# A change to a kernel

A Trainium2 kernel in Tile. Each change is traced through the code before it is run; then its result is given, and at the end why.

## The inputs

From the reference program:

~~~python
D_MODEL = 1024
BATCH = 1
SEQ = 512
DEPTH = 2
N_BRANCH = 4
BRANCH_WIDTH = 256
HEAD_DIM = 64
N_HEADS = BRANCH_WIDTH // HEAD_DIM
MLA_Q_RANK = 256
MLA_KV_RANK = 128
MLA_NOPE_DIM = 64
MLA_ROPE_DIM = 32
MLA_V_DIM = BRANCH_WIDTH // N_HEADS
ROPE_BASE = 10000.0
CONV_CH = BRANCH_WIDTH
CONV_WIDTH = 31
FORGET_BIAS_INIT = 3.0
Q_BLOCK = 128
N_GROUPS = 4
EXPERTS_PER_GROUP = 8
N_EXPERTS = N_GROUPS * EXPERTS_PER_GROUP
TOP_K = 2
EXPERT_FF = 256
ROW_BLOCK = 128
NORM_EPS = 1e-5
IN_SPLITS = (MLA_Q_RANK, MLA_KV_RANK, MLA_ROPE_DIM, 3 * BRANCH_WIDTH, 2 * CONV_CH, 3 * BRANCH_WIDTH, N_HEADS, N_BRANCH * D_MODEL)
N_IN = sum(IN_SPLITS)
kernel_name = 'hybrid_mla_stickbreak_conformer_fox_hiermoe'
~~~

The reference program's inputs, by name, type and shape:

~~~text
x: float32 [1, 512, 1024]
positions: int32 [1, 512]
w_in: float32 [2, 1024, 6564]
b_gate: float32 [2, 4096]
b_forget: float32 [2, 4]
mla_q_norm: float32 [2, 256]
mla_kv_norm: float32 [2, 128]
mla_w_uq: float32 [2, 256, 384]
mla_w_ukv: float32 [2, 128, 512]
conv_w: float32 [2, 31, 256]
conv_b: float32 [2, 256]
conv_ln_g: float32 [2, 256]
conv_ln_b: float32 [2, 256]
w_branch: float32 [2, 4, 256, 1024]
w_o: float32 [2, 1024, 1024]
ln1_g: float32 [2, 1024]
ln1_b: float32 [2, 1024]
w_router_group: float32 [2, 1024, 4]
b_router_group: float32 [2, 4]
w_router_expert: float32 [2, 1024, 32]
b_router_expert: float32 [2, 32]
w_exp_gate: float32 [2, 32, 1024, 256]
w_exp_up: float32 [2, 32, 1024, 256]
w_exp_down: float32 [2, 32, 256, 1024]
ln2_g: float32 [2, 1024]
ln2_b: float32 [2, 1024]
~~~

## The kernel

This version passes the check below. Parts that the changes do not touch are left out, as marked.

~~~python
from contextlib import ExitStack
import ml_dtypes
import numpy as np
import concourse.bass as bass
import concourse.tile as tile
from concourse import mybir
from concourse._compat import with_exitstack
F32 = mybir.dt.float32
F32R = mybir.dt.float32r
BF = mybir.dt.bfloat16
I32 = mybir.dt.int32
U32 = mybir.dt.uint32
AF = mybir.ActivationFunctionType
OP = mybir.AluOpType
# ... lines 15 to 18 left out
L = 2
S = 512
D = 1024
KD = D // 128
# ... lines 23 to 25 left out
NE = 32
SLOTS = 1024
CAP = 128
HALF = 64
LEAD, WIDE = 4, 4
UNITS = (NE - WIDE) // 2 + WIDE
OVER = 16
NO_ROW = 2048.0
BOUND = "offsets follow from counts of the router's choices, which add up to the number of slots"
C_ID, C_SUF, C_STRICT, C_STEP, C_PRE, C_MISC = 0, 128, 256, 384, 896, 928
# ... lines 36 to 46 left out
class Op:
    def __init__(self, f=None, h=None, l=None):
        self.f, self.h, self.l = f, h, l
# ... lines 50 to 52 left out
def consts_array():
# ... lines 54 to 75 left out
    key = np.where(e < LEAD, 2.0 ** 20 * (LEAD - e), 0) + NE - 1 - e
    c[:, C_KEY:C_KEY + NE] = key
    c[:NE, C_KEYC] = key
    c[:, C_WIN:C_WIN + 4] = CAP * np.arange(4)
    c[:, C_UNIT:C_UNIT + UNITS + OVER] = CAP * np.arange(UNITS + OVER)
# ... lines 81 to 89 left out
def mixer_moe_kernel(ctx: ExitStack, tc: tile.TileContext, a, out, dbg=None):
    nc = tc.nc
    PE, ACT, DVE, POOL, SP = nc.tensor, nc.scalar, nc.vector, nc.gpsimd, nc.sync
    consts = ctx.enter_context(tc.tile_pool(name="consts", bufs=1))
    small = ctx.enter_context(tc.tile_pool(name="small", bufs=2))
    ps = ctx.enter_context(tc.tile_pool(name="ps", bufs=2, space=PSUM))
    dram = ctx.enter_context(tc.tile_pool(name="dram", bufs=1, space=DRAM))
    MR, HLB, UB = 2, 4, 28
    ER, ER2 = 11, 4
    N_T0 = 42
    LOADS = {4: ("x1",), 3: ("x1", "nxt"), 2: ("nxt", "ln")}
    LOADS_END = {4: ("x1",), 3: ("x1",), 2: ("ln",)}
    FILL, ROPE_AT = "kqag", 5
    ONACT, DVE_STATS = (), ((0,), (3,))
    HOT = POOL
    assert UNITS + OVER <= C_ROW - C_UNIT
    order = mybir.DependencyInfo(mybir.DependencyClass.NoSync, mybir.DependencyReason.DATA)
    table = dict(pre=None, users=[])
    def act(out_, in_, func, **kw):
        inst = ACT.activation(out_, in_, func, **kw)
        if func not in (AF.Copy, AF.Identity, AF.Abs, AF.Square):
            if table["pre"] is not None:
                tc.add_manual_dep(inst.ins, table["pre"].ins.name, order, reason="activation table")
            table["users"].append(inst)
# ... lines 114 to 123 left out
    def mm(o, x, y, start, stop):
        if x.h is not None and y.h is not None:
# ... lines 126 to 130 left out
    def group(o, pairs):
        for i, (x, y) in enumerate(pairs):
# ... lines 133 to 140 left out
        return ps.tile([128, 512], F32, name="ps_" + tag, tag=tag, bufs=bufs)
    def ps_mm():
        return pbank("mm", 3)
    def ps_s():
        return pbank("s", 2)
    def ps_t():
        return pbank("t", 1)
    def ps_p():
        return pbank("p", 1)
    def ps_y():
        return pbank("y", 1)
    class Ring:
        def __init__(self, first, n):
            self.parts, self.at = [(first, n)], 0
        def more(self, pl, n):
            assert self.at <= self.parts[0][1]
            self.parts.append((pl, n))
        def last(self, shape, name):
            pl, n = self.parts[0]
            return pl.tile(shape, F32, name=name, tag="er0", bufs=n)
        def tile(self, shape, name):
            at = self.at % sum(n for _, n in self.parts)
            self.at += 1
            for i, (pl, n) in enumerate(self.parts):
                if at < n:
                    return pl.tile(shape, F32, name=name, tag="er%d" % i, bufs=n)
                at -= n
    class Stream:
        def __init__(self, pl, tag, bufs, width):
            self.pl, self.tag, self.bufs, self.width = pl, tag, bufs, width
            self.todo, self.have, self.issued, self.limit, self.queue = [], [], 0, 1 << 30, SP
        def add(self, src):
            self.todo.append(src)
        def buffer(self):
            return self.pl.tile([128, self.width], F32, name=self.tag, tag=self.tag, bufs=self.bufs)
        def fill(self):
            while self.todo and len(self.have) < self.bufs - 1 and self.issued < self.limit:
                self.issued += 1
                src = self.todo.pop(0)
                if callable(src):
                    src = src()
                n = src.shape[-1]
                r = self.buffer()
                self.queue.dma_start(r[:, :n], src)
                self.have.append(r[:, :n])
        def get(self):
            self.fill()
            r = self.have.pop(0)
            self.fill()
            return r
    def split_chunk(pl, src, width, bufs):
        n = src.shape[-1]
        h = pl.tile([128, width], F32R, name="wh", tag="wh", bufs=bufs)
        l = pl.tile([128, width], F32R, name="wl", tag="wl", bufs=bufs)
        split(h[:, :n], l[:, :n], src)
        return h[:, :n], l[:, :n]
    def split_group(pl, raw, c):
        nk = raw.shape[-1] // c // 2
# ... lines 199 to 232 left out
    raws.limit = 1
# ... lines 234 to 243 left out
    raws.limit = 1 << 30
# ... lines 245 to 249 left out
    bfc = consts.tile([128, 5, 128], BF, name="bfc")
    SP.dma_start(bfc, a["consts_bf"])
    id_b, caus_b, diag_b, pre_b = (bfc[:, j] for j in range(4))
    suf_r = consts.tile([128, 128], F32R, name="suf_r")
    act(suf_r, neg_suf, AF.Copy)
    ones_b = consts.tile([128, 128], BF, name="ones_b")
# ... lines 256 to 261 left out
    x1_dram = dram.tile([S, D], F32, name="x1_dram")
# ... lines 263 to 265 left out
    def mixer(l, wpool_, wts, raws, xpool, xh, xl, par, ready):
        X = Op(h=xh, l=xl)
# ... lines 268 to 322 left out
        def pv(py, hh, kt, v, h, t, first, last):
            PE.matmul(py[hh * 64:hh * 64 + 64, kt * 128:], v_get(v, kt, h), t, start=first, stop=last,
                      skip_group_check=True)
# ... lines 326 to 348 left out
        class sticks:
            def __init__(self, v):
                self.v, self.items = v, [(h, kt) for h in range(4) for kt in (3, 2, 1, 0)]
                self.pz, self.e, self.hl, self.at, self.acc, self.py = {}, {}, {}, {}, {}, {}
# ... lines 353 to 531 left out
        def ev_sbk(c, p):
            sbl.append(ap.tile([128, S], F32R, name="sbl", tag="u", bufs=UB))
# ... lines 534 to 681 left out
        class projection:
            def __init__(self, evac, c=256, widths=(128, 128)):
                self.evac, self.c, self.widths, self.w = evac, c, widths, []
# ... lines 685 to 718 left out
        at = max(at_k + 6, 10)
# ... lines 720 to 722 left out
        at = max(at + 1, at_q + 6)
# ... lines 724 to 727 left out
        with tc.manual_schedule():
            use_table("natural_log_exp_and_others")
            table["pre"] = None
            for i in range(max(20, at)):
                z, u = divmod(i, 4)
                first, loads = [], mid[i]
# ... lines 734 to 783 left out
        R = routing(rp)
        xsrc = a["x"] if l == 0 else x_dram
        r = []
        for t in range(4):
            r.append(rp.tile([128, D], F32, name="r", bufs=4))
# ... lines 789 to 797 left out
        wf = rp.tile([128, KD, 36], F32, name="wf")
        ws = rp.tile([128, 2, 36], F32, name="ws")
        st, mv, pw, pc, pl, xt = {}, {}, {}, {}, {}, {}
        def evac(t, hf, p):
            rv = r[t][:, hf * 512:(hf + 1) * 512]
            DVE.scalar_tensor_tensor(rv, rv, ALPHA, p, op0=OP.mult, op1=OP.add)
            if hf == 0:
                st[t] = small.tile([128, 2, 6], F32, name="st", bufs=4)
# ... lines 806 to 818 left out
        def columns(t):
            pc[t] = [ps_y(), ps_mm()] if t % 2 else [ps_s(), ps_s()]
            for k in range(KD):
                PE.transpose(pc[t][k // 4][:, k % 4 * 128:k % 4 * 128 + 128], r[t][:, k * 128:(k + 1) * 128], ident)
        def scaled(t):
            xt[t] = rp.tile([128, KD, 128], F32, name="xt", bufs=2)
            for k in range(KD):
                pk, gk, bk = (pc[t][k // 4][:, k % 4 * 128:k % 4 * 128 + 128], par[:, P_L1G + k:P_L1G + k + 1],
                              par[:, P_L1B + k:P_L1B + k + 1])
                if t == 3 and k < 4:
                    DVE.tensor_scalar(xt[t][:, k], pk, gk, bk, op0=OP.mult, op1=OP.add)
                else:
                    act(xt[t][:, k], pk, AF.Identity, scale=gk, bias=bk)
        def router(t):
            pl[t] = ps_t()
            for k in range(KD):
                PE.matmul(pl[t][:, :36], xt[t][:, k], wr[:, k], start=k == 0, stop=k == KD - 1)
        def logits(t):
            DVE.tensor_tensor(R.lg[:, t, :36], pl[t][:, :36], br, op=OP.add)
        def affine(t, eng=POOL, queue=POOL):
            eng.tensor_tensor(r[t], r[t], lng, op=OP.mult)
            eng.tensor_tensor(r[t], r[t], lnb, op=OP.add)
            queue.dma_start(x1_dram[t * 128:(t + 1) * 128], r[t])
        def fold_norm():
            for q, at in ((1, P_L1B), (0, P_L1G)):
                DVE.tensor_tensor(wf, wr, bc(par[:, at:at + KD, None], [128, KD, 36]), op=OP.mult)
                DVE.tensor_reduce(ws[:, q], wf.rearrange("p k n -> p n k"), axis=AX.X, op=OP.add)
        def fold_sums():
            p = ps_p()
            PE.matmul(p[:, :72], ones_n, ws.rearrange("p q n -> p (q n)"), start=True, stop=True)
            DVE.tensor_copy(ws[:, 0], p[:, :36])
            DVE.tensor_tensor(ws[:, 1], br, p[:, 36:72], op=OP.subtract)
# ... lines 851 to 865 stand in the diff
            act(m[:, 2:3], m[:, 1:2], AF.Sqrt, bias=eps_t)
            DVE.reciprocal(m[:, 2:3], m[:, 2:3])
        def raw_logits(t):
            lg = R.lg[:, t, :36]
            DVE.scalar_tensor_tensor(lg, ws[:, 0], mv[t][:, 0:1], pl[t][:, :36], op0=OP.mult, op1=OP.add)
            DVE.scalar_tensor_tensor(lg, lg, mv[t][:, 2:3], ws[:, 1], op0=OP.mult, op1=OP.add)
        def raw_affine(t):
            m, lo, hi = mv[t], slice(0, 512), slice(512, 1024)
            DVE.scalar_tensor_tensor(m[:, 3:4], m[:, 0:1], -1.0, m[:, 2:3], op0=OP.mult, op1=OP.mult)
            DVE.scalar_tensor_tensor(r[t][:, lo], r[t][:, lo], m[:, 0:1], lng[:, lo], op0=OP.subtract, op1=OP.mult)
            DVE.scalar_tensor_tensor(r[t][:, lo], r[t][:, lo], m[:, 2:3], lnb[:, lo], op0=OP.mult, op1=OP.add)
# ... lines 877 to 883 stand in the diff
        for q in range(2):
            raw = raws.get()
            for c in range(2):
                wo.append(wo_chunk(wts, HLB, raw[:, c * 1024:(c + 1) * 1024]))
        for t in range(4):
            evac(t, 0, po[t])
        project(0, 0, KD)
        normalize(0)
        fold_norm()
        project(1, 0, KD)
# ... lines 894 to 901 left out
        project(2, 4, KD)
        router(0)
# ... lines 904 to 906 left out
        logits(0)
        R.choose(0)
        columns(2)
        affine(2)
        scaled(2)
# ... lines 912 to 921 stand in the diff
        R.ep = ep
        ring = Ring(ep, ER)
        est = Stream(ep, "er", ER + ER2 - 1, 2048)
        est.buffer = lambda: ring.tile([128, 2048], "er")
        gs = []
        for n in range(2):
            g = ring.tile([128, 2, D], "g")
            DVE.memset(g[:, 0, :1], 0.0)
            gs += [g[:, 0], g[:, 1]]
        for e in range(0, LEAD, 2):
            for c in range(2):
                for j in range(2):
# ... lines 934 to 955 stand in the diff
    def bc(x, shape):
        return x.to_broadcast(shape)
    class routing:
        def __init__(self, rp):
            U = lambda name, shape, dt=F32: rp.tile([128] + list(shape), dt, name=name)
            T = lambda name, shape, dt=F32: small.tile([128] + list(shape), dt, name=name, bufs=1)
            self.lg = T("lg", [4, 40])
            DVE.memset(self.lg[:, :, 36:], NEG)
            self.g8, self.e8 = T("g8", [4, 8]), T("e8", [4, 8])
            self.gi, self.ei = U("gi", [4, 8], U32), U("ei", [4, 8], U32)
            self.gsel, self.ml = U("gsel", [4, 4]), U("ml", [2, NE])
# ... lines 967 to 972 stand in the diff
            for t in ts:
                DVE.max(self.g8[:, t], lg[:, t, 32:])
            for t in ts:
                DVE.max_index(self.gi[:, t], self.g8[:, t], lg[:, t, 32:])
            for t in ts:
                DVE.tensor_tensor(self.gsel[:, t], num4, bc(self.gi[:, t, 0:1], [128, 4]), op=OP.not_equal)
            for t in ts:
                DVE.scalar_tensor_tensor(self.ml[:, t % 2].rearrange("p (g j) -> p g j", j=8),
                                         bc(self.gsel[:, t, :, None], [128, 4, 8]), NEG,
                                         lg[:, t, :32].rearrange("p (g j) -> p g j", j=8), op0=OP.mult, op1=OP.add)
            for t in ts:
                DVE.max(self.e8[:, t], self.ml[:, t % 2])
            for t in ts:
                DVE.max_index(self.ei[:, t], self.e8[:, t], self.ml[:, t % 2])
            n, w = len(ts), slice(ts[0], ts[-1] + 1)
            for dst, op in ((self.oo, OP.is_equal), (self.lt, OP.is_gt)):
                DVE.tensor_tensor(dst[:, :, w], bc(num32[:, None, None], [128, 2, n, NE]),
                                  bc(self.ei[:, w, 0:2, None], [128, n, 2, NE]).rearrange("p t q e -> p q t e"), op=op)
            for q, src in enumerate((self.oo, self.lt)):
                DVE.tensor_tensor(self.ob[:, q, w], src[:, 0, w], src[:, 1, w], op=OP.add)
        def count(self, t):
            ob = self.ob[:, 0, t]
            if t == 0:
                self.pr = ps_p()
            prv = self.pr[:, :128].rearrange("p (t e) -> p t e", e=NE)
            PE.matmul(prv[:, t], pre_b, ob, start=t == 0, stop=False, skip_group_check=True)
# ... lines 999 to 1004 stand in the diff
            pc = self.pc = ps_y()[:, :128]
            for t in range(4):
                PE.matmul(pc[:32], self.ob[:, 0, t], ones_b, start=t == 0, stop=t == 3)
        def slots(self, rp, scratch):
            T = lambda name, shape, dt=F32: rp.tile([128] + list(shape), dt, name=name)
            num8 = cst[:, C_MISC + 4:C_MISC + 12]
            tokid = cst[:, C_MISC + 56:C_MISC + 64].rearrange("p (w t) -> p w t", t=4)
# ... lines 1012 to 1018 stand in the diff
            PE.matmul(pst[:, 32:64], cnb[:32], ident[:32, :32], start=True, stop=True)
            prod = scratch[:, :8 * NE].rearrange("p (q t e) -> p q t e", t=4, e=NE)
            DVE.tensor_tensor(prod, self.oo, bc(prv[:, None], [128, 2, 4, NE]), op=OP.mult)
            slot = T("slot", [2, 4])
            DVE.tensor_reduce(slot, prod, axis=AX.X, op=OP.add)
            hi = T("hi", [2, 4, 1])
            DVE.tensor_scalar(hi[:, :, :, 0], slot, 63.5, TO_128, op0=OP.subtract, op1=OP.add)
            low = T("low", [2, 4])
            DVE.scalar_tensor_tensor(low, hi[:, :, :, 0], TO_128, slot, op0=OP.subtract, op1=OP.subtract)
            hone = T("hone", [2, 4, 8])
            DVE.scalar_tensor_tensor(hone.rearrange("p q t h -> p (q t) h"),
                                     bc(hi.rearrange("p q t o -> p (q t) o"), [128, 8, 8]), TO_128,
                                     bc(num8[:, None, :], [128, 8, 8]), op0=OP.subtract, op1=OP.is_equal)
            hval = T("hval", [2, 4, 2, 8], BF)
# ... lines 1033 to 1039 stand in the diff
                    for w in range(2):
                        PE.matmul(pt_[:, :8], rone[:, q, t], hval[:, q, t, w], start=q + t + w == 0,
                                  stop=q + t + w == 5)
            toki = small.tile([128, 8], I32, name="toki")
            DVE.tensor_copy(toki, pt_[:, :8])
            self.pst = pst
            self.prs = self.ep.tile([128, 4, NE], F32, name="prs", bufs=1)
            ACT.copy(self.prs, prv)
            self.oos = self.ep.tile([128, 2, 4, NE], BF, name="oos", bufs=1)
            DVE.tensor_copy(self.oos, self.oo)
            return toki
        def plan(self):
            T = lambda name, n: self.kp.tile([128, n], F32, name=name, bufs=1)
            tb, c = self.tb, self.cnb[:NE, 0:1]
            off_r, cnt_r = tb[:NE, 0], tb[:NE, 1]
            io = cst[:NE, C_MISC + 16:C_MISC + 48]
            col = T("plan", 16)[:NE]
            rank, full, cap, base, off, exc, nwin, ovw, end, ecol = (col[:, j:j + 1] for j in range(10))
            vb = col[:, 10:11]
            rows = col[:, 11:14]
            m32 = T("m32", NE)[:NE]
            key = T("key", NE)[:NE]
            keyc = T("keyc", 1)[:NE]
# ... lines 1063 to 1065 left out
            DVE.tensor_reduce(rank, m32, axis=AX.X, op=OP.add)
            perm = T("perm", NE)[:NE]
            DVE.tensor_scalar(perm, io, rank, None, op0=OP.is_equal)
            DVE.tensor_tensor(m32, cnt_r, neg_suf[:NE, :NE], op=OP.mult)
            DVE.tensor_reduce(off, m32, axis=AX.X, op=OP.add)
            DVE.scalar_tensor_tensor(off, off, -1.0, c, op0=OP.mult, op1=OP.subtract)
            DVE.tensor_scalar(base, rank, float(LEAD), 0.0, op0=OP.subtract, op1=OP.max)
            DVE.tensor_scalar(full, base, float(WIDE), float(HALF), op0=OP.min, op1=OP.mult)
            DVE.scalar_tensor_tensor(base, rank, float(HALF), full, op0=OP.mult, op1=OP.add)
            DVE.tensor_scalar(cap, rank, float(LEAD), float(HALF), op0=OP.is_ge, op1=OP.mult)
            DVE.tensor_scalar(full, rank, float(LEAD + WIDE), None, op0=OP.is_lt)
            DVE.tensor_tensor(cap, cap, full, op=OP.mult)
            DVE.tensor_scalar(cap, cap, float(HALF), None, op0=OP.add)
            DVE.tensor_tensor(exc, c, cap, op=OP.subtract)
            w4 = T("w4", 4)[:NE]
            DVE.tensor_scalar(w4, cst[:NE, C_WIN:C_WIN + 4], exc, None, op0=OP.is_lt)
            DVE.tensor_reduce(nwin, w4, axis=AX.X, op=OP.add)
            DVE.tensor_copy(ecol, cst[:NE, C_MISC + 56:C_MISC + 57])
            p = ps_t()
            PE.matmul(p[:NE, 128:129], cst[:NE, C_PRE:C_PRE + NE], nwin, start=True, stop=True)
            PE.matmul(p[0:1, 0:NE], ecol, perm, start=True, stop=True)
# ... lines 1087 to 1092 stand in the diff
            DVE.tensor_scalar(s2, io[:, :OVER], end, None, op0=OP.is_lt)
            DVE.tensor_tensor(sel, sel, s2, op=OP.mult)
            DVE.tensor_tensor(rows[:, 1:2], off, cap, op=OP.add)
            DVE.scalar_tensor_tensor(vb, ovw, -float(CAP), rows[:, 1:2], op0=OP.mult, op1=OP.add)
            DVE.tensor_tensor(rows[:, 0:1], base, off, op=OP.subtract)
            DVE.tensor_tensor(rows[:, 2:3], cap, base, op=OP.add)
            DVE.scalar_tensor_tensor(rows[:, 2:3], ovw, float(CAP), rows[:, 2:3], op0=OP.mult, op1=OP.subtract)
            DVE.tensor_scalar(rows[:, 2:3], rows[:, 2:3], float(UNITS * CAP), None, op0=OP.add)
            dg = self.kp.tile([128, 3, NE], F32, name="dg", bufs=1)[:NE]
            for k in range(3):
                DVE.tensor_scalar(dg[:, k], ident[:NE, :NE], rows[:, k:k + 1], -1.0, op0=OP.mult, op1=OP.mult)
            p = ps_t()
            PE.matmul(p[0:1, 0:OVER], ecol, sel, start=True, stop=True)
# ... lines 1106 to 1121 stand in the diff
            DVE.tensor_tensor(o, o, row(2), op=OP.mult)
            DVE.tensor_tensor(q, self.prs, row(0), op=OP.add)
            DVE.tensor_tensor(o, o, q, op=OP.add)
            prod = T("rowp", [2, 4, NE])
            DVE.tensor_tensor(prod, self.oos, bc(o[:, None], [128, 2, 4, NE]), op=OP.mult)
            row8 = T("row8", [2, 4])
            DVE.tensor_reduce(row8, prod, axis=AX.X, op=OP.add)
            n = UNITS + OVER
            hi, low = T("rhi", [8, 1]), T("rlow", [8])
            r8 = row8.rearrange("p q t -> p (q t)")
            DVE.tensor_scalar(hi[:, :, 0], r8, 63.5, TO_128, op0=OP.subtract, op1=OP.add)
            DVE.scalar_tensor_tensor(low, hi[:, :, 0], TO_128, r8, op0=OP.subtract, op1=OP.subtract)
            hone = T("rhone", [8, n], BF)
            DVE.scalar_tensor_tensor(hone, bc(hi, [128, 8, n]), TO_128,
                                     bc(cst[:, None, C_UNIT:C_UNIT + n], [128, 8, n]), op0=OP.subtract, op1=OP.is_equal)
            hv = T("rhv", [2, 8, n], BF)
            DVE.tensor_tensor(hv[:, 0], hone, bc(cst[:, C_ROW:C_ROW + 8, None], [128, 8, n]), op=OP.mult)
            DVE.tensor_scalar(hv[:, 1], hone, cst[:, C_ROW + 8:C_ROW + 9], None, op0=OP.mult)
            one = T("rone2", [8, 128], BF)
            p = ps_t()
            for j in range(8):
                DVE.tensor_scalar(one[:, j], bfc[:, 4], low[:, j:j + 1], 0.0, op0=OP.add, op1=OP.is_equal)
                for w in range(2):
                    PE.matmul(p[:, :n], one[:, j], hv[:, w, j], start=j + w == 0, stop=j + w == 8)
            rowi = self.kp.tile([128, n], I32, name="rowi")
            DVE.tensor_scalar(rowi, p[:, :n], -1.0, NO_ROW, op0=OP.mult, op1=OP.add)
            self.rowi = rowi
        def weigh(self):
            tb = self.tb = self.kp.tile([128, 2, NE], F32, name="tb", bufs=1)
            DVE.tensor_copy(tb, self.pst[:, :64].rearrange("p (q e) -> p q e", e=NE))
            self.ge = self.kp.tile([128, 4, 4], F32, name="ge", bufs=1)
            self.d2 = self.kp.tile([128, 4, 1], F32, name="d2", bufs=1)
            DVE.tensor_tensor(self.ge, self.lg[:, :, 32:36], bc(self.g8[:, :, 0:1], [128, 4, 4]), op=OP.subtract)
            DVE.tensor_tensor(self.d2, self.e8[:, :, 1:2], self.e8[:, :, 0:1], op=OP.subtract)
        def weigh_exp(self):
            ACT.preload_act_table_set("exp_and_others")
            table.update(pre=None, users=[])
            act(self.ge, self.ge, AF.Exp)
            act(self.d2, self.d2, AF.Exp)
            ACT.preload_act_table_set("silu_and_others")
            table.update(users=[])
    def moe(l, R, toki, manual, epool, ring, est, gs):
        regs = R.regs
        spool, sp_ = pool("spool", "right")
        xs = sp_.tile([128, KD, SLOTS + CAP], F32, name="xs")
        ering, er2 = pool("est2")
        ring.more(er2, ER2)
        apool, xa = pool("xa")
        bpool, xb = pool("xb")
        R.kp = xb
        st = {}
        nxt = []
        w1 = small.tile([128, 4, 1], F32, name="w1")
        w2 = small.tile([128, 4, 1], F32, name="w2")
# ... lines 1176 to 1178 left out
        def at(j, engines):
            return val(j, engines, NE - 1)
        units = [(r, r + 1) for r in range(0, LEAD, 2)]
        pairs = [(r, r + 1) for r in range(LEAD + WIDE, NE, 2)]
        for i in range(WIDE):
            units += [(LEAD + i,)] + pairs[i * len(pairs) // WIDE:(i + 1) * len(pairs) // WIDE]
        wide = lambda u: len(units[u]) == 1
        row0 = lambda r: r * HALF + HALF * min(max(r - LEAD, 0), WIDE)
        def expert(r, what, c):
            if r < LEAD:
                return a[what][l, r, :, c * 2048:(c + 1) * 2048]
            def f():
                e = val(slice(r, r + 1), (ENG.SP,), NE - 1)
                return a[what][l][bass.ds(e, 1), :, c * 2048:(c + 1) * 2048].rearrange("o p c -> p (o c)")
            return f
        for i, u in enumerate(units):
            if i >= LEAD // 2:
# ... lines 1196 to 1213 stand in the diff
                off = val(slice(NE + r, NE + r + 1), (eng,), SLOTS)
                op(xw[:, :, j * HALF:(j + 1) * HALF], xs[:, :, bass.ds(off + plus if plus else off, HALF)])
            st[u] = dict(X=xw)
        def gemm(u, c):
            s_ = st[u]
            if c == 0:
                s_["p"] = ps_mm()
                s_["w"] = []
            if c % 2 == 0:
                s_["w"] = [est.get().rearrange("p (k n) -> p k n", n=512) for r in units[u]]
            for k in (2 * c, 2 * c + 1):
                for h, w in zip(halves(u), s_["w"]):
                    PE.matmul(s_["p"][h], s_["X"][:, k, h], w[:, k % 4], start=k == 0, stop=k == KD - 1,
                              skip_group_check=True)
        def hidden(key):
            s_ = st[key]
            p = s_["p"]
            sg = xb.tile([128, 256], F32, name="sg", tag="sg", bufs=2)
            act(sg, p[:, :256], AF.Silu)
            DVE.tensor_tensor(sg, sg, p[:, 256:512], op=OP.mult)
            s_["sg"] = sg
        def hidden_t(key):
            s_ = st[key]
            pt = ps_t()
            for c in range(2):
                PE.transpose(pt[:, c * 128:(c + 1) * 128], s_["sg"][:, c * 128:(c + 1) * 128], ident)
            ht = xb.tile([128, 2, 128], F32, name="ht", tag="ht", bufs=2)
            act(ht, pt[:, :256].rearrange("p (c n) -> p c n", n=128), AF.Copy)
            s_["ht"] = ht
# ... lines 1243 to 1250 left out
        def down(u):
            s_ = st.pop(u)
            ws = [est.get().rearrange("p (c n) -> p c n", n=D) for r in units[u]]
            ob = xb.tile([128, D], F32, name="ob", tag="ob", bufs=2)
            for hf in range(2):
                p = ps_s()
                for c in range(2):
                    for h, w in zip(halves(u), ws):
                        PE.matmul(p[h], s_["ht"][:, c, h], w[:, c, hf * 512:(hf + 1) * 512], start=c == 0, stop=c == 1,
                                  skip_group_check=True)
                evict(ob, hf, p)
            i = row0(units[u][0]) // CAP
            scatter(ob, R.rowi[:, i:i + 1])
        def weigh():
            gsum = small.tile([128, 4, 1], F32, name="gsum", bufs=1)
            DVE.tensor_reduce(gsum[:, :, 0], R.ge, axis=AX.X, op=OP.add)
            DVE.tensor_scalar(w1, R.d2, 1.0, None, op0=OP.add)
            DVE.tensor_tensor(w1, w1, gsum, op=OP.mult)
            DVE.reciprocal(w1, w1)
            DVE.tensor_tensor(w2, R.d2, w1, op=OP.mult)
        x1, ln = [], []
        def last_loads(name):
            if name == "nxt" and l + 1 == L:
                return
            dst = ring.last([128, 2, D], name)
            if name == "x1":
                t = len(x1)
                x1.append(dst)
                SP.dma_start(dst, x1_dram[t * 256:(t + 1) * 256].rearrange("(t p) d -> p t d", p=128))
            elif name == "ln":
                ln.append(dst)
                SP.dma_start(dst[:, 0], a["ln2_g"][l:l + 1].to_broadcast([128, D]))
                SP.dma_start(dst[:, 1], a["ln2_b"][l:l + 1].to_broadcast([128, D]))
            else:
                dst = dst.rearrange("p a d -> p (a d)")
                SP.dma_start(dst, mixer_weights(l + 1)[len(nxt)])
                nxt.append(dst)
        gs += [xb.tile([128, D], F32, name="g", tag="ob", bufs=2) for j in range(2)] + gs[:2]
        def gather(j):
# ... lines 1290 to 1303 stand in the diff
                    PE.transpose(p[:, k * 128:(k + 1) * 128], gs[j][:, (hf * 4 + k) * 128:(hf * 4 + k + 1) * 128],
# ... lines 1305 to 1324 stand in the diff
                if u + 1 < UNITS:
                    gemm(u + 1, c)
                if c == 1:
                    hidden_t(u)
            if u + 1 < UNITS:
                hidden(u + 1)
            down(u)
            for name in (LOADS_END if l + 1 == L else LOADS).get(UNITS - u, ()):
# ... lines 1333 to 1336 left out
        nv = nc.values_load(regs[0:1, 2 * NE + 2 * OVER:2 * NE + 2 * OVER + 1], min_val=0, max_val=OVER,
                            skip_runtime_bounds_check_because=BOUND)
        with tc.For_i(0, nv, 1) as j:
            v = val(bass.ds(j + 2 * NE + OVER, 1), (ENG.DVE,), SLOTS)
            ev = val(bass.ds(j + 2 * NE, 1), (ENG.SP,), NE - 1)
            xw = xa.tile([128, KD, CAP], F32, name="xw", tag="xw", bufs=2)
            DVE.tensor_copy(xw, xs[:, :, bass.ds(v, CAP)])
            oi = xb.tile([128, 1], I32, name="oi")
            DVE.tensor_copy(oi, R.rowi[:, bass.ds(j + UNITS, 1)])
            p = ps_mm()
            for c in range(4):
                w = xa.tile([128, 2, 512], F32, name="ow", tag="xw", bufs=2)
                SP.dma_start(w.rearrange("p k n -> p (k n)"),
                             a["w_gu"][l][bass.ds(ev, 1), :, c * 1024:(c + 1) * 1024].rearrange("o p c -> p (o c)"))
                for k in range(2):
                    PE.matmul(p, xw[:, 2 * c + k], w[:, k], start=c + k == 0, stop=c + k == 4)
            st["o"] = dict(p=p)
# ... lines 1354 to 1362 left out
            ob = xb.tile([128, D], F32, name="ob", tag="ob", bufs=2)
# ... lines 1364 to 1369 left out
    def combine(l, dst, w1, w2, xp, ln, nxt, ring, epool):
# ... lines 1371 to 1375 left out
        def add(t, q):
            DVE.scalar_tensor_tensor(x2[t], yt[t][:, q], (w1, w2)[q][:, t], x2[t], op0=OP.mult, op1=OP.add)
        def stats(t):
# ... lines 1379 to 1385 left out
            st = small.tile([128, 2, 6], F32, name="st", bufs=4)
# ... lines 1387 to 1419 left out
        with tc.manual_schedule():
# ... lines 1421 to 1427 left out
            if not last:
# ... lines 1429 to 1434 left out
                X = Op(h=dst[1], l=dst[2])
# ... lines 1436 to 1479 left out
def layout(inp):
# ... lines 1481 to 1510 left out
    kp = lambda v: v.reshape(L, NE, KD, 128, 256).transpose(0, 1, 3, 2, 4)
# ... lines 1512 to 1545 left out
~~~

## The check

Each version is built for the chip and then run in the instruction-level simulator with its race detector on. The run must end, and the outputs must be finite and agree with the reference within bounds. A version can fail by a data race, a semaphore race, a deadlock, NaN or inf, wrong values, a read of memory that it has not written, or a refusal by the build. The simulator fills memory that was never written with NaN and refuses most reads of bytes that still belong to an earlier tile. Tile gives a tile its slot at its first write; tiles of one tag take their slots in the order in which the code first writes them, while other ready work may be reordered; a deadlock over slots is found when the kernel is built. The race detector takes semaphore waits and drains, with what follows from them, as order. Queue order serves between TensorE's matmuls and transposes, except in the row-tile case below; on another engine it does not order a compute instruction's write after an earlier compute instruction's read, whatever the distance. It also counts as data races, when nothing orders them, two engines on one PSUM bank and 32-partition quadrant, reads included; two matmuls from different row tiles of one tiling mode into one bank and quadrant; and two Pool instructions in which different Q7 cores both read or both write the same 16 partitions, the cores being counted from each operand's start partition. A wait on an engine's compute instruction covers its earlier compute instructions. Most reads of SBUF or PSUM bytes last written under another tensor's name are refused, padding included.

## Change 1, to the kernel above

~~~diff
--- before.py
+++ after.py
@@ -851,15 +851,16 @@
         def raw_columns(t, hf):
             if hf == 0:
                 xt[t] = rp.tile([128, KD, 128], F32, name="xt", bufs=2)
-            p = ps_mm() if hf else ps_y()
+                pc[t] = [ps_y(), ps_mm()]
+            p = pc[t][hf]
             for k in range(4):
                 PE.transpose(p[:, k * 128:k * 128 + 128], r[t][:, (hf * 4 + k) * 128:(hf * 4 + k + 1) * 128], ident)
             act(xt[t][:, hf * 4:hf * 4 + 4], p.rearrange("p (k c) -> p k c", c=128), AF.Copy)
         def raw_router(t, hf):
             if hf == 0:
-                pl[t] = ps_s()
+                pl[t] = pl[t - 1][:, 64:]
             for k in range(hf * 4, hf * 4 + 4):
-                PE.matmul(pl[t][:, :36], xt[t][:, k], wf[:, k], start=k == 0, stop=k == KD - 1)
+                PE.matmul(pl[t][:, :36], xt[t][:, k], wf[:, k], start=k == 0, stop=k == KD - 1, skip_group_check=True)
         def raw_stats(t):
             m = mv[t] = small.tile([128, 4], F32, name="mv", bufs=4)
             DVE.bn_aggr(m[:, 0:2], st[t])
@@ -877,7 +878,18 @@
             act(r[t][:, hi], r[t][:, hi], AF.Identity, scale=m[:, 2:3], bias=m[:, 3:4])
             POOL.tensor_tensor(r[t][:, hi], r[t][:, hi], lng[:, hi], op=OP.mult)
             POOL.tensor_tensor(r[t][:, hi], r[t][:, hi], lnb[:, hi], op=OP.add)
-            SP.dma_start(x1_dram[t * 128:(t + 1) * 128], r[t])
+            POOL.dma_start(x1_dram[t * 128:(t + 1) * 128], r[t])
+        def lead(t):
+            m = small.tile([128, LEAD, 1], F32, name="lm", bufs=2)
+            DVE.scalar_tensor_tensor(m[:, :, 0], R.rank(t), 1.0, R.ob[:, 0, t, :LEAD], op0=OP.add, op1=OP.mult)
+            one = R.ep.tile([128, LEAD, HALF], F32, name="lone", bufs=2)
+            DVE.tensor_tensor(one, bc(bfc[:, 4, None, 1:HALF + 1], [128, LEAD, HALF]), bc(m, [128, LEAD, HALF]),
+                              op=OP.is_equal)
+            if t == 0:
+                R.lead.extend((ps_s(), ps_s(), ps_mm(), ps_mm()))
+            for k in range(KD):
+                PE.matmul(R.lead[k // 2][:, k % 2 * 256:k % 2 * 256 + 256], r[t][:, k * 128:(k + 1) * 128],
+                          one.rearrange("p e j -> p (e j)"), start=t + k % 2 == 0, stop=t == 3, skip_group_check=True)
         manual = tc.manual_schedule()
         manual.__enter__()
         wo = []
@@ -912,10 +924,8 @@
         router(1)
         raw_columns(3, 0)
         project(3, 4, KD)
-        logits(1)
-        R.choose(1)
+        router(2)
         R.count(0)
-        R.count(1)
         for p in (fpool, ypool, mpool):
             close(p)
         epool, ep = pool("est", "right")
@@ -934,22 +944,31 @@
                     est.add(a["w_gu"][l, e + j, :, c * 2048:(c + 1) * 2048])
         for j in range(2):
             est.add(a["w_dn"][l, j])
+        for j in range(2, 4):
+            est.add(a["w_dn"][l, j])
         est.queue = SP
         est.limit = ER - 2
         est.fill()
         evac(3, 1, pw.pop(3))
         raw_stats(3)
-        router(2)
+        raw_router(3, 0)
         raw_columns(3, 1)
-        raw_router(3, 0)
         raw_router(3, 1)
+        logits(1)
+        logits(2)
+        R.choose(1, 2)
+        R.count(1)
+        R.count(2)
+        lead(0)
+        raw_logits(3)
+        R.choose(3)
         raw_affine(3)
-        logits(2)
-        raw_logits(3)
-        R.choose(2, 3)
-        R.count(2)
         R.count(3)
+        R.totals()
+        lead(1)
+        lead(2)
         toki = R.slots(rp, lng)
+        lead(3)
         for p in (rpool, wpool_):
             close(p)
         return R, toki, manual, epool, ring, est, gs
@@ -967,6 +986,9 @@
             self.oo, self.lt, self.ob = U("oo", [2, 4, NE], BF), U("lt", [2, 4, NE], BF), U("ob", [2, 4, NE], BF)
             self.regs = T("regs", [100], I32)[:1]
             DVE.memset(self.regs, 0)
+            self.lead = []
+        def rank(self, t):
+            return self.pr[:, 128 + t * LEAD:128 + (t + 1) * LEAD]
         def choose(self, *ts):
             num4, num32 = cst[:, C_MISC + 12:C_MISC + 16], cst[:, C_MISC + 16:C_MISC + 48]
             lg = self.lg
@@ -999,6 +1021,9 @@
             if t < 3:
                 PE.matmul(prv[:, t + 1:], ones_b, bc(ob[:, None], [128, 3 - t, NE]), start=False, stop=False,
                           skip_group_check=True)
+                PE.matmul(self.pr[:, 128 + (t + 1) * LEAD:128 + 4 * LEAD].rearrange("p (t e) -> p t e", e=LEAD), ones_b,
+                          bc(ob[:, None, :LEAD], [128, 3 - t, LEAD]), start=False, stop=False, skip_group_check=True)
+            PE.matmul(self.rank(t), pre_b, ob[:, :LEAD], start=False, stop=False, skip_group_check=True)
             PE.matmul(prv, ones_b, bc(self.ob[:, 1, t, None], [128, 4, NE]), start=False, stop=t == 3,
                       skip_group_check=True)
         def totals(self):
@@ -1012,7 +1037,6 @@
             io = bfc[:, 4]
             prv = self.pr[:, :128].rearrange("p (t e) -> p t e", e=NE)
             cnb = self.cnb = small.tile([128, 128], F32, name="cnb", bufs=1)
-            self.totals()
             ACT.copy(cnb[:32], self.pc[:32])
             pst = ps_t()
             PE.matmul(pst[:, 0:32], cnb[:32], cst[:32, C_PRE:C_PRE + 32], start=True, stop=True)
@@ -1033,7 +1057,7 @@
             for w in range(2):
                 HOT.tensor_tensor(hval[:, :, :, w], hone, bc(tokid[:, w, None, :, None], [128, 2, 4, 8]), op=OP.mult)
             rone = T("rone", [2, 4, 128], BF)
-            pt_ = ps_mm()
+            pt_ = ps_y()
             for q in range(2):
                 for t in range(4):
                     DVE.tensor_scalar(rone[:, q, t], io, low[:, q, t:t + 1], 0.0, op0=OP.add, op1=OP.is_equal)
@@ -1087,6 +1111,10 @@
             PE.matmul(p[0:1, NE:2 * NE], off, perm, start=True, stop=True)
             DVE.tensor_copy(self.regs[:, 0:2 * NE], p[0:1, 0:2 * NE])
             DVE.tensor_copy(ovw, p[:NE, 128:129])
+            self.parts = io, ecol, nwin, ovw, end, off, cap, base, vb, rows
+        def left_over(self):
+            io, ecol, nwin, ovw, end, off, cap, base, vb, rows = self.parts
+            T = lambda name, n: self.kp.tile([128, n], F32, name=name, bufs=1)
             DVE.tensor_tensor(end, ovw, nwin, op=OP.add)
             sel, s2 = T("sel", OVER)[:NE], T("sel2", OVER)[:NE]
             DVE.tensor_scalar(sel, io[:, :OVER], ovw, None, op0=OP.is_ge)
@@ -1106,16 +1134,15 @@
             PE.matmul(p[0:1, OVER:2 * OVER], vb, sel, start=True, stop=True)
             PE.matmul(p[0:1, 2 * OVER:2 * OVER + 1], nwin, one_c[:NE], start=True, stop=True)
             PE.matmul(p[:, 128:128 + 3 * NE], ones_n[:NE], dg.rearrange("p k e -> p (k e)"), start=True, stop=True)
-            self.ovp = p
-        def rows(self):
-            p = self.ovp
-            T = lambda name, shape, dt=F32: self.kp.tile([128] + list(shape), dt, name=name, bufs=1)
-            bt = T("bt", [3, NE])
-            ov = T("ov", [2 * OVER + 1])[:1]
+            bt = self.bt = self.kp.tile([128, 3, NE], F32, name="bt", bufs=1)
+            ov = self.kp.tile([128, 2 * OVER + 1], F32, name="ov", bufs=1)[:1]
             DVE.tensor_copy(bt, p[:, 128:128 + 3 * NE].rearrange("p (k e) -> p k e", e=NE))
             DVE.tensor_copy(ov, p[0:1, 0:2 * OVER + 1])
             DVE.tensor_tensor(ov[:, OVER:2 * OVER], ov[:, OVER:2 * OVER], cst[:1, C_UNIT:C_UNIT + OVER], op=OP.add)
             DVE.tensor_copy(self.regs[:, 2 * NE:2 * NE + 2 * OVER + 1], ov)
+        def rows(self):
+            T = lambda name, shape, dt=F32: self.kp.tile([128] + list(shape), dt, name=name, bufs=1)
+            bt = self.bt
             o, q = T("rowo", [4, NE]), T("rowq", [4, NE])
             row = lambda k: bc(bt[:, k:k + 1], [128, 4, NE])
             DVE.tensor_tensor(o, self.prs, row(1), op=OP.is_ge)
@@ -1196,18 +1223,20 @@
                 for c in range(2):
                     for r in u:
                         est.add(expert(r, "w_gu", c))
-                for r in units[i - 1]:
+                for r in units[i - 1] if i > LEAD // 2 else ():
                     est.add(expert(r, "w_dn", 0))
         for r in units[-1]:
             est.add(expert(r, "w_dn", 0))
         def halves(u):
             return [slice(0, CAP)] if wide(u) else [slice(0, HALF), slice(HALF, CAP)]
-        def window(u, at0=None):
+        def lead_window(u):
             xw = xa.tile([128, KD, CAP], F32, name="xw", tag="xw", bufs=2)
-            if at0 is not None:
-                DVE.tensor_copy(xw[:, :, at0[1]], xs[:, :, at0[0]])
-                st[u] = dict(X=xw)
-                return
+            for b, p in enumerate(R.lead):
+                (DVE.tensor_copy if b % 2 else ACT.copy)(xw[:, 2 * b:2 * b + 2], p.rearrange("p (k n) -> p k n", k=2)[
+                    :, :, u * CAP:(u + 1) * CAP])
+            st[u] = dict(X=xw)
+        def window(u):
+            xw = xa.tile([128, KD, CAP], F32, name="xw", tag="xw", bufs=2)
             for j in range(2):
                 eng, op = ((ENG.DVE, DVE.tensor_copy), (ENG.Activation, ACT.copy))[j]
                 r, plus = (units[u][0], j * HALF) if wide(u) else (units[u][j], 0)
@@ -1290,14 +1319,7 @@
             POOL.indirect_dma_start(out=gs[j], out_offset=None, in_=x1_dram[:, :],
                                     in_offset=bass.IndirectOffsetOnAxis(ap=toki[:, j:j + 1], axis=0),
                                     bounds_check=S - 1, oob_is_err=False)
-        est.limit = LEAD * 2 + 2
-        est.fill()
-        for j in range(6):
-            gather(j)
-        R.weigh()
-        R.plan()
-        R.weigh_exp()
-        for j in range(8):
+        def turned(j):
             for hf in range(2):
                 p = (ps_p() if hf else ps_y()) if j % 2 else ps_s()
                 for k in range(4):
@@ -1305,20 +1327,50 @@
                                  ident)
                 (ACT.copy if hf or j in ONACT else DVE.tensor_copy)(xs[:, hf * 4:hf * 4 + 4, j * 128:(j + 1) * 128],
                                                                     p.rearrange("p (k c) -> p k c", c=128))
-            if j < 2:
-                gather(j + 6)
-            if j == 1:
-                POOL.memset(xs[:, :, SLOTS:], 0.0)
-                est.limit = 1 << 30
-                est.fill()
-        window(0)
-        window(1)
+        est.limit = LEAD * 3
+        est.fill()
+        for j in range(6):
+            gather(j)
+        POOL.memset(xs[:, :, SLOTS:], 0.0)
+        lead_window(0)
+        lead_window(1)
+        R.weigh()
+        gemm(0, 0)
+        gemm(0, 1)
+        R.plan()
+        R.weigh_exp()
+        est.limit = 1 << 30
+        est.fill()
+        gemm(0, 2)
+        gemm(0, 3)
+        R.left_over()
+        hidden(0)
+        gemm(1, 0)
+        gemm(1, 1)
+        hidden_t(0)
         R.rows()
+        turned(0)
+        gather(6)
+        turned(1)
+        gather(7)
+        gemm(1, 2)
+        gemm(1, 3)
+        hidden(1)
+        turned(2)
+        down(0)
+        turned(3)
+        hidden_t(1)
+        turned(4)
+        down(1)
+        for j in range(5, 8):
+            turned(j)
+        window(2)
+        window(3)
         weigh()
         for c in range(4):
-            gemm(0, c)
-        hidden(0)
-        for u in range(UNITS):
+            gemm(2, c)
+        hidden(2)
+        for u in range(2, UNITS):
             if u + 2 < UNITS:
                 window(u + 2)
             for c in range(4):
~~~

### Trace

1. Hunks in order.
 - raw_columns: the y and mm tiles are named at hf 0.
 - raw_router: pl[3] becomes columns 64 on of pl[2]'s t bank.
 - raw_affine: the r[3] store moves to the POOL queue. New lead(t): tiles lm and lone, four banks (s, s, mm, mm).
 - Mixer tail: router(2) is before logits(1), and counts, totals and leads are reordered. Two more w_dn loads are queued.
 - routing: R.lead, rank(t), and rank columns 128..143 of the pr bank.
 - slots: totals() leaves, and pt_ goes from mm to y.
 - plan is split into plan and left_over, and left_over also takes the first copies of rows. bt becomes an attribute.
 - moe: the loads skip the w_dn of units[0]; lead_window replaces window for units 0 and 1; turned(j) is interleaved with gemm, hidden and down of units 0 and 1; the loop starts at u=2.

2. pl[3]: does its start damage pl[2]? `start=k == 0` clears only bits over the bank. router(2) issued its last matmul earlier, and TensorE completes matmuls in program order. The Trainium skill's PSUM page says that bits, not data, are cleared, so pl[2][:, :36] survives until logits(2). Columns 64..99 fit in the 512.

3. router(2) now precedes logits(1), and tag t has one buffer: `return pbank("t", 1)`. Its first matmul therefore waits until logits(1) has read pl[1]. Does logits(1) need anything after router(2) on PE? DVE before it runs memset of g, evac(3,1) and raw_stats(3). evac needs project(3, 4, KD), which is ahead of router(2). The Sqrt on ACT follows raw_columns(3,0), whose transposes are also ahead. The engine dependencies have no cycle here; only a scheduler with one strict order across engines would stick, and the printed lines do not show one.

4. Rank columns: count(0) opens with start on prv[:, 0], clearing the bank's bits. Then the ones_b matmul first writes rank(1..3) by overwriting, and pre_b first writes rank(0). At t=1, ones_b adds to rank 2 and 3, and pre_b adds to rank 1; t=3 adds only pre_b. So rank is the number of earlier tokens on that expert, without the lt offset. The last rank matmul has stop=False, but the skill gives stop no effect on hardware. lead reads pr after the matching count, and Tile orders the bank.

5. lead(t): m = (rank+1)*ob, which is 0 for an unchosen expert. The comparison uses columns 1..64 of bfc[:, 4], which slots treats as 0..127. Rank 0 matches j=0, rank 63 matches j=63, and rank 64 or more matches none. Output is 256 columns per k, two k per bank, 2 KiB in all. At t=0, k even starts; k odd finds cleared bits and overwrites; t=1..3 accumulate; t=3 ends after raw_affine(3). One input per DVE instruction is in PSUM (rank), so the operands are legal. The two s banks and two mm banks stay held until lead_window. Between, raw_columns(3,1) can use the third mm bank, written before lead(0), and pt_ has moved to y. This hunk gives the right columns.

6. lead_window(u): each bank viewed as [128, 2, 256], columns u*128..u*128+127, gives experts 2u and 2u+1, agreeing with units (0,1),(2,3). ACT and DVE take different banks b. Both windows are copied before gemm(0,0), so the s and mm banks come free.

7. Weight order: the stream already holds gate weights for four lead experts, w_dn 0,1 and now 2,3. The loop adds w_dn of units[i-1] only for i > 2, so units[1] is not queued twice. Demand is gemm 0, gemm 1, down 0, down 1. That is consistent, and est.limit = 12 equals 8+4.

8. plan and left_over: self.parts carries the ten views. plan's first ps_t is read by the copies to regs and ovw before left_over writes the second. weigh reads pst before plan. bt is written in left_over before rows() reads it. That order is sound.

9. The gather buffers: gs has four ring halves, then two xb tiles `tag="ob", bufs=2` as gs[4], gs[5], then gs[0], gs[1] again. gather(4) and gather(5) first write both ob slots. gather(6) follows turned(0) and gather(7) follows turned(1), so those overwrites come after their readers in code.

10. When do gs[4] and gs[5] give up their slots? Their readers are turned(4) and turned(5). But the code runs `turned(2)`, `down(0)`, `turned(3)`, `hidden_t(1)`, `turned(4)`, `down(1)`. down(0) has `ob = xb.tile([128, D], F32, name="ob", tag="ob", bufs=2)`: a third tile of the tag, first written by evict(ob, 0, p). Both slots are taken, so that evict waits for the transposes in turned(4) that read gs[4]. Formerly all eight turns came before the first down, so this wait did not exist.

11. Can turned(4) run ahead while the evict waits? For even j it takes `ps_s()` for each half, and tag s has two buffers. down(0) wrote two ps_s tiles first, one per hf, and each is released only after its evict. Tiles of one tag are first written in code order, so turned(4) cannot take an s slot before down(0)'s tiles. Both of those wait on ob. The chain: turned(4) hf 0 waits for down(0)'s first s tile; its reader evict(ob, 0, p) waits for an ob slot; the ob slot waits for turned(4). Closed on itself.

12. Could any line break it? evict's body is not printed, but it takes p and ob, and scatter(ob) follows, so it must write ob from p. The other ob slot, gs[5], is released only by turned(5), later still, and by odd j on y and p. ob's slots follow the tag's order, and turned(5) comes after turned(4) on PE in manual scheduling. Even taken alone, turned(5)'s slot cannot serve unless PE passes turned(4). No alternative buffer exists.

13. Remaining: down(1) stands ahead of turned(5), but turned(5) uses y and p, so this adds at most a wait. The loop from u=2 calls window(4) when u=2, after window(2) and window(3); gemm(2) is done by then, so xw's two slots turn over.

14. Weighing: the cycle over tags ob and s in steps 10 and 11 is certain whatever the timing, and slots are resolved at the build, ahead of any value check. The wait of step 3 is only a weaker possibility of the same kind. The forecast is a deadlock between down(0) and turned(4).

Verdict before the run: it deadlocks (chance of passing: 4 in 100).

### Result

The version deadlocked.

~~~text
DeadlockException: Deadlock detected!
Tile regs_9041 (needed by I-9042, InstMemset from kernel.py::988) is waiting for a slot of tag 'regs' (without tag= or offset=, a tile's tag is its name) of pool 'small' (bufs=1); all of that tag's slots are held by regs_3473.
Tile ob_4286 (needed by I-4292, InstActivation from kernel.py::1276) is waiting for a slot of tag 'ob' (without tag= or offset=, a tile's tag is its name) of pool 'xb' (bufs=2); all of that tag's slots are held by g_3992, g_3993.
Tile ps_s_4319 (needed by I-4320, InstMatmult from kernel.py::1326) is waiting for a slot of tag 's' of pool 'ps' (bufs=2); all of that tag's slots are held by ps_s_4287, ps_s_4293.
Tile er_4334 (needed by I-4335, InstDMACopy from kernel.py::184) is waiting for a slot of tag 'er0' of pool 'est' (bufs=11); all of that tag's slots are held by er_4087, er_4092, er_4097, er_4102, er_4146, er_4151, er_4246, er_4251, er_4279, er_4284, g_3778.
If the tiles on a line above must be live at the same time, raise bufs= for their tag or give some of them another tag.
  line 1594, in kernel: with tile.TileContext(nc) as tc:
~~~

## Trying a fix

Steps 10 and 11 found this fault. ob_4286 is the first down(0)'s output, g_3992 and g_3993 are gs[4] and gs[5], ps_s_4287 and ps_s_4293 are down(0)'s banks, and ps_s_4319 is turned(4)'s. The er_4334 and regs_9041 lines only wait behind the cycle.

~~~diff
--- before.py
+++ after.py
@@ -1357,11 +1357,11 @@
         gemm(1, 3)
         hidden(1)
+        turned(4)
+        down(0)
+        turned(5)
+        hidden_t(1)
         turned(2)
-        down(0)
-        turned(3)
-        hidden_t(1)
-        turned(4)
         down(1)
-        for j in range(5, 8):
+        for j in (3, 6, 7):
             turned(j)
         window(2)
~~~

turned(4) and turned(5) now release one ob slot before each of down(0) and down(1), and the alternation of bank tags stays. The ring half of gs[2] and gs[3] is released later, so the load er_4284 waits for turned(3); neither down needs that load, since w_dn 2 and 3 are queued earlier. All eight turns still precede window(2). A value fault or race that the deadlock hid is the main risk. Chance of passing: 79 in 100.

The patched version passed the check.

The pass confirms that releasing gs[4] before `down(0)` and gs[5] before `down(1)` removes the deadlock; the patched version was not run on a chip. Whether gs[5] had to move was not tested alone, nor was the forecast wait of a ring load. The patch cures the fault and keeps the interleaving, but `turned(3)` now follows `down(1)`. Another place to mend is the `gs +=` line, with a separate tag if xb has room.

## Why change 1 failed

The deciding rule is that a tile waits at its first write for a slot of its tag, and that tiles of one tag are first written in code order. The check's description states it. Before the change all eight turns stood ahead of the first `down`, so both borrowed `ob` slots had been read out before an output tile asked for one.

On a chip. The build stops while the instructions are being ordered, so no program exists and nothing reaches a chip.

The trace in hindsight. Steps 10 and 11 decided it, and the message confirms both links. One false step: step 1 says "the loads skip the w_dn of units[0]". At i = 2 the skipped entry is units[1]; units[0] was never added by that loop. Step 7 has it right. Step 12 leaned on `evict`, whose body is left out, and on PE order; the InstActivation that waits for the `ob` slot bears out that it writes `ob`. Step 4 rests on `pre_b`, built in left-out lines; the pass agrees with it. Step 3's doubt is answered: the patched version keeps that order and passes. Step 13's claim that `down(1)` ahead of `turned(5)` only adds a wait was not run, since the patch moved both turns. The `er0` and `regs` lines were not foreseen.

To carry over. When a change moves the first write of a tile ahead of the last uses of earlier tiles of its tag, list who holds the tag's slots and which code releases them. Then check whether that release can itself wait on the moved code, through another tag, here `s`, or through the order of an engine's queue.
